# Final sum and output norm: one fetch buffer per token tile, in-place output, relocated gain and scratch buffers

A Trainium2 kernel in raw Bass, reviewed for correctness before it was run.

## The reference

~~~python
import math
import jax, jax.numpy as jnp
from jax import lax
import numpy as np
D_MODEL = 1024
BATCH = 1
SEQ = 1024
DEPTH = 1
DEC_BATCH = 8
DEC_SEQ = 8
PAST_LEN = 8192
PAGE_SIZE = 128
D_MIX = D_MODEL
D_S5 = D_MIX // 2
D_LRU = D_MIX - D_S5
S5_GROUP = 16
S5_GROUPS = D_S5 // S5_GROUP
S5_STATE = 64
LRU_HEADS = 8
LRU_HEAD_DIM = D_LRU // LRU_HEADS
CONV_W = 4
LRU_C = 8.0
N_MEM = 256
XA_HEADS = 4
XA_HEAD_DIM = D_MODEL // XA_HEADS
N_EXPERT_GROUPS = 4
EXPERTS_PER_GROUP = 8
N_EXPERTS = N_EXPERT_GROUPS * EXPERTS_PER_GROUP
TOP_K_IN_GROUP = 2
D_FF_EXPERT = D_MODEL // 4
EPS = 1e-6
kernel_name = "hymba_s5_rglru_hiermoe_step"
def _rmsnorm(x, g):
    xf = x.astype(jnp.float32)
    y = xf * lax.rsqrt(jnp.mean(xf * xf, axis=-1, keepdims=True) + EPS)
    return (y * g.astype(jnp.float32)).astype(x.dtype)
def _complex_diag_combine(e1, e2):
    a1r, a1i, b1r, b1i = e1
    a2r, a2i, b2r, b2i = e2
    return (a2r * a1r - a2i * a1i,
            a2r * a1i + a2i * a1r,
            a2r * b1r - a2i * b1i + b2r,
            a2r * b1i + a2i * b1r + b2i)
def _real_diag_combine(e1, e2):
    a1, b1 = e1
    a2, b2 = e2
    return a2 * a1, a2 * b1 + b2
def _s5(u, h0_re, h0_im, lam_re, lam_im, log_dt, b_re, b_im, c_re, c_im, d_skip, w_glu, b_glu):
    f32 = jnp.float32
    bsz, s, _ = u.shape
    uf = u.astype(f32).reshape(bsz, s, S5_GROUPS, S5_GROUP)
    lr = lam_re.astype(f32)
    li = lam_im.astype(f32)
    dt = jnp.exp(log_dt.astype(f32))[:, None]
    mag = jnp.exp(lr * dt)
    ab_re = mag * jnp.cos(li * dt)
    ab_im = mag * jnp.sin(li * dt)
    den = lr * lr + li * li
    nr = ab_re - 1.0
    f_re = (nr * lr + ab_im * li) / den
    f_im = (ab_im * lr - nr * li) / den
    br = b_re.astype(f32)
    bi = b_im.astype(f32)
    bb_re = f_re[..., None] * br - f_im[..., None] * bi
    bb_im = f_re[..., None] * bi + f_im[..., None] * br
    bu_re = jnp.einsum("bsgc,gnc->bsgn", uf, bb_re)
    bu_im = jnp.einsum("bsgc,gnc->bsgn", uf, bb_im)
    h0r = h0_re.astype(f32)
    h0i = h0_im.astype(f32)
    bu_re = bu_re.at[:, 0].add(ab_re * h0r - ab_im * h0i)
    bu_im = bu_im.at[:, 0].add(ab_re * h0i + ab_im * h0r)
    a_re = jnp.broadcast_to(ab_re, bu_re.shape)
    a_im = jnp.broadcast_to(ab_im, bu_im.shape)
    _, _, h_re, h_im = lax.associative_scan(_complex_diag_combine, (a_re, a_im, bu_re, bu_im), axis=1)
    y = (jnp.einsum("bsgn,gcn->bsgc", h_re, c_re.astype(f32))
         - jnp.einsum("bsgn,gcn->bsgc", h_im, c_im.astype(f32))
         + d_skip.astype(f32) * uf)
    y = jax.nn.gelu(y.reshape(bsz, s, D_S5)).astype(u.dtype)
    out = y * jax.nn.sigmoid(y @ w_glu + b_glu)
    return out, h_re[:, -1], h_im[:, -1]
def _rglru(xb, gb, h0, conv_buf, conv_w, conv_b, w_a, b_a, w_x, b_x, lam):
    f32 = jnp.float32
    bsz, s, _ = xb.shape
    xp = jnp.concatenate([conv_buf.astype(xb.dtype), xb], axis=1)
    xc = conv_b + xp[:, 0:s] * conv_w[0]
    for k in range(1, CONV_W):
        xc = xc + xp[:, k:k + s] * conv_w[k]
    new_buf = xp[:, s:]
    xcf = xc.astype(f32)
    xh = xcf.reshape(bsz, s, LRU_HEADS, LRU_HEAD_DIM)
    r = jax.nn.sigmoid(jnp.einsum("bshi,hij->bshj", xh, w_a.astype(f32)) + b_a.astype(f32)).reshape(bsz, s, D_LRU)
    ig = jax.nn.sigmoid(jnp.einsum("bshi,hij->bshj", xh, w_x.astype(f32)) + b_x.astype(f32)).reshape(bsz, s, D_LRU)
    log_a = -LRU_C * r * jax.nn.softplus(-lam.astype(f32))
    a = jnp.exp(log_a)
    b = jnp.sqrt(-jnp.expm1(2.0 * log_a)) * (ig * xcf)
    b = b.at[:, 0].add(a[:, 0] * h0.astype(f32))
    _, h = lax.associative_scan(_real_diag_combine, (a, b), axis=1)
    y = (h * jax.nn.gelu(gb.astype(f32))).astype(xb.dtype)
    return y, h[:, -1], new_buf
def _mem_kv(mem, g_mem, w_k, w_v):
    bsz = mem.shape[0]
    m = _rmsnorm(mem, g_mem)
    k = (m @ w_k).reshape(bsz, N_MEM, XA_HEADS, XA_HEAD_DIM)
    v = (m @ w_v).reshape(bsz, N_MEM, XA_HEADS, XA_HEAD_DIM)
    return k, v
def _cross_attend(x, mem_k, mem_v, g, w_q, w_o):
    bsz, s, _ = x.shape
    h = _rmsnorm(x, g)
    q = (h @ w_q).reshape(bsz, s, XA_HEADS, XA_HEAD_DIM).astype(jnp.float32)
    sc = jnp.einsum("bshd,bmhd->bhsm", q, mem_k.astype(jnp.float32)) * (XA_HEAD_DIM ** -0.5)
    p = jax.nn.softmax(sc, axis=-1)
    o = jnp.einsum("bhsm,bmhd->bshd", p, mem_v.astype(jnp.float32)).reshape(bsz, s, D_MODEL)
    return o.astype(x.dtype) @ w_o
def _hier_moe(x, g, w_group, w_expert, w_gate, w_up, w_down):
    f32 = jnp.float32
    bsz, s, _ = x.shape
    hf = _rmsnorm(x, g).reshape(bsz * s, D_MODEL)
    lg = (hf @ w_group).astype(f32)
    pg = jax.nn.softmax(lg, axis=-1)
    _, gsel = lax.top_k(lg, 1)
    g_onehot = jax.nn.one_hot(gsel[:, 0], N_EXPERT_GROUPS, dtype=f32)
    pg_sel = jnp.sum(pg * g_onehot, axis=-1, keepdims=True)
    le = (hf @ w_expert).astype(f32).reshape(-1, N_EXPERT_GROUPS, EXPERTS_PER_GROUP)
    le_sel = jnp.einsum("tge,tg->te", le, g_onehot)
    top_v, top_i = lax.top_k(le_sel, TOP_K_IN_GROUP)
    gate_w = jax.nn.softmax(top_v, axis=-1) * pg_sel
    expert_id = gsel * EXPERTS_PER_GROUP + top_i
    combine = jnp.sum(jax.nn.one_hot(expert_id, N_EXPERTS, dtype=f32) * gate_w[..., None], axis=1)
    act = jax.nn.silu(jnp.einsum("td,edf->tef", hf, w_gate)) * jnp.einsum("td,edf->tef", hf, w_up)
    out = jnp.einsum("tef,efd->td", act * combine[..., None].astype(act.dtype), w_down)
    return out.reshape(bsz, s, D_MODEL).astype(x.dtype)
def _layer(x, mem_k, mem_v, s5_re, s5_im, lru_h, lru_conv, w):
    h = _rmsnorm(x, w["g_mix"])
    proj = h @ w["w_in"]
    u_s5 = proj[..., :D_S5]
    x_lru = proj[..., D_S5:D_S5 + D_LRU]
    g_lru = proj[..., D_S5 + D_LRU:]
    y_s5, s5_re_n, s5_im_n = _s5(u_s5, s5_re, s5_im, w["s5_lam_re"], w["s5_lam_im"], w["s5_log_dt"],
                                 w["s5_b_re"], w["s5_b_im"], w["s5_c_re"], w["s5_c_im"], w["s5_d"],
                                 w["s5_w_glu"], w["s5_b_glu"])
    y_lru, lru_h_n, lru_conv_n = _rglru(x_lru, g_lru, lru_h, lru_conv, w["lru_conv_w"], w["lru_conv_b"],
                                        w["lru_w_a"], w["lru_b_a"], w["lru_w_x"], w["lru_b_x"], w["lru_lam"])
    x = x + jnp.concatenate([y_s5, y_lru], axis=-1) @ w["w_out"]
    x = x + _cross_attend(x, mem_k, mem_v, w["g_xa"], w["xa_w_q"], w["xa_w_o"])
    x = x + _hier_moe(x, w["g_moe"], w["moe_w_group"], w["moe_w_expert"], w["moe_w_gate"], w["moe_w_up"], w["moe_w_down"])
    return x, s5_re_n, s5_im_n, lru_h_n, lru_conv_n
def setup_inputs(seed: int = 0) -> dict:
    key = jax.random.key(seed)
    ks = iter(jax.random.split(key, 64))
    f32 = jnp.float32
    L = DEPTH
    def nrm(shape, scale):
        return scale * jax.random.normal(next(ks), shape, f32)
    n_idx = jnp.arange(S5_STATE, dtype=f32)
    a_c = jax.random.uniform(next(ks), (L, D_LRU), f32, 0.9, 0.999)
    a_base = a_c ** (1.0 / LRU_C)
    return {
        "x_prompt": nrm((BATCH, SEQ, D_MODEL), 1.0),
        "x_sample": nrm((DEC_BATCH, DEC_SEQ, D_MODEL), 1.0),
        "mem_prompt": nrm((BATCH, N_MEM, D_MODEL), 1.0),
        "cache_mem_k": nrm((L, DEC_BATCH, N_MEM, XA_HEADS, XA_HEAD_DIM), 1.0),
        "cache_mem_v": nrm((L, DEC_BATCH, N_MEM, XA_HEADS, XA_HEAD_DIM), 1.0),
        "state_s5_re": nrm((L, DEC_BATCH, S5_GROUPS, S5_STATE), 0.3),
        "state_s5_im": nrm((L, DEC_BATCH, S5_GROUPS, S5_STATE), 0.3),
        "state_lru_h": nrm((L, DEC_BATCH, D_LRU), 0.5),
        "state_lru_conv": nrm((L, DEC_BATCH, CONV_W - 1, D_LRU), 1.0),
        "g_mix": 1.0 + nrm((L, D_MODEL), 0.02),
        "w_in": nrm((L, D_MODEL, D_S5 + 2 * D_LRU), D_MODEL ** -0.5),
        "s5_lam_re": -0.5 + nrm((L, S5_GROUPS, S5_STATE), 0.01),
        "s5_lam_im": math.pi * n_idx + nrm((L, S5_GROUPS, S5_STATE), 0.01),
        "s5_log_dt": jax.random.uniform(next(ks), (L, S5_GROUPS), f32, math.log(1e-3), math.log(1e-1)),
        "s5_b_re": nrm((L, S5_GROUPS, S5_STATE, S5_GROUP), (2 * S5_GROUP) ** -0.5),
        "s5_b_im": nrm((L, S5_GROUPS, S5_STATE, S5_GROUP), (2 * S5_GROUP) ** -0.5),
        "s5_c_re": nrm((L, S5_GROUPS, S5_GROUP, S5_STATE), (2 * S5_STATE) ** -0.5),
        "s5_c_im": nrm((L, S5_GROUPS, S5_GROUP, S5_STATE), (2 * S5_STATE) ** -0.5),
        "s5_d": nrm((L, S5_GROUPS, S5_GROUP), 1.0),
        "s5_w_glu": nrm((L, D_S5, D_S5), D_S5 ** -0.5),
        "s5_b_glu": nrm((L, D_S5), 0.02),
        "lru_conv_w": nrm((L, CONV_W, D_LRU), CONV_W ** -0.5),
        "lru_conv_b": nrm((L, D_LRU), 0.02),
        "lru_w_a": nrm((L, LRU_HEADS, LRU_HEAD_DIM, LRU_HEAD_DIM), LRU_HEAD_DIM ** -0.5),
        "lru_b_a": nrm((L, LRU_HEADS, LRU_HEAD_DIM), 0.02),
        "lru_w_x": nrm((L, LRU_HEADS, LRU_HEAD_DIM, LRU_HEAD_DIM), LRU_HEAD_DIM ** -0.5),
        "lru_b_x": nrm((L, LRU_HEADS, LRU_HEAD_DIM), 0.02),
        "lru_lam": jnp.log(a_base) - jnp.log1p(-a_base),
        "w_out": nrm((L, D_MIX, D_MODEL), D_MIX ** -0.5),
        "g_xa": 1.0 + nrm((L, D_MODEL), 0.02),
        "g_mem": 1.0 + nrm((L, D_MODEL), 0.02),
        "xa_w_q": nrm((L, D_MODEL, D_MODEL), D_MODEL ** -0.5),
        "xa_w_k": nrm((L, D_MODEL, D_MODEL), D_MODEL ** -0.5),
        "xa_w_v": nrm((L, D_MODEL, D_MODEL), D_MODEL ** -0.5),
        "xa_w_o": nrm((L, D_MODEL, D_MODEL), D_MODEL ** -0.5),
        "g_moe": 1.0 + nrm((L, D_MODEL), 0.02),
        "moe_w_group": nrm((L, D_MODEL, N_EXPERT_GROUPS), D_MODEL ** -0.5),
        "moe_w_expert": nrm((L, D_MODEL, N_EXPERTS), D_MODEL ** -0.5),
        "moe_w_gate": nrm((L, N_EXPERTS, D_MODEL, D_FF_EXPERT), D_MODEL ** -0.5),
        "moe_w_up": nrm((L, N_EXPERTS, D_MODEL, D_FF_EXPERT), D_MODEL ** -0.5),
        "moe_w_down": nrm((L, N_EXPERTS, D_FF_EXPERT, D_MODEL), D_FF_EXPERT ** -0.5),
        "g_final": 1.0 + nrm((D_MODEL,), 0.02),
    }
def reference(x_prompt, x_sample, mem_prompt, cache_mem_k, cache_mem_v, state_s5_re, state_s5_im,
              state_lru_h, state_lru_conv, g_mix, w_in, s5_lam_re, s5_lam_im, s5_log_dt, s5_b_re, s5_b_im,
              s5_c_re, s5_c_im, s5_d, s5_w_glu, s5_b_glu, lru_conv_w, lru_conv_b, lru_w_a, lru_b_a, lru_w_x,
              lru_b_x, lru_lam, w_out, g_xa, g_mem, xa_w_q, xa_w_k, xa_w_v, xa_w_o, g_moe, moe_w_group,
              moe_w_expert, moe_w_gate, moe_w_up, moe_w_down, g_final):
    f32 = jnp.float32
    xp = x_prompt
    xs = x_sample
    mk_p, mv_p = [], []
    s5r_p, s5i_p, lh_p, lc_p = [], [], [], []
    s5r_s, s5i_s, lh_s, lc_s = [], [], [], []
    for l in range(DEPTH):
        w = {
            "g_mix": g_mix[l], "w_in": w_in[l],
            "s5_lam_re": s5_lam_re[l], "s5_lam_im": s5_lam_im[l], "s5_log_dt": s5_log_dt[l],
            "s5_b_re": s5_b_re[l], "s5_b_im": s5_b_im[l], "s5_c_re": s5_c_re[l], "s5_c_im": s5_c_im[l],
            "s5_d": s5_d[l], "s5_w_glu": s5_w_glu[l], "s5_b_glu": s5_b_glu[l],
            "lru_conv_w": lru_conv_w[l], "lru_conv_b": lru_conv_b[l], "lru_w_a": lru_w_a[l],
            "lru_b_a": lru_b_a[l], "lru_w_x": lru_w_x[l], "lru_b_x": lru_b_x[l], "lru_lam": lru_lam[l],
            "w_out": w_out[l], "g_xa": g_xa[l], "xa_w_q": xa_w_q[l], "xa_w_o": xa_w_o[l],
            "g_moe": g_moe[l], "moe_w_group": moe_w_group[l], "moe_w_expert": moe_w_expert[l],
            "moe_w_gate": moe_w_gate[l], "moe_w_up": moe_w_up[l], "moe_w_down": moe_w_down[l],
        }
        mk, mv = _mem_kv(mem_prompt, g_mem[l], xa_w_k[l], xa_w_v[l])
        zr = jnp.zeros((BATCH, S5_GROUPS, S5_STATE), f32)
        zh = jnp.zeros((BATCH, D_LRU), f32)
        zc = jnp.zeros((BATCH, CONV_W - 1, D_LRU), xp.dtype)
        xp, a1, a2, a3, a4 = _layer(xp, mk, mv, zr, zr, zh, zc, w)
        mk_p.append(mk)
        mv_p.append(mv)
        s5r_p.append(a1)
        s5i_p.append(a2)
        lh_p.append(a3)
        lc_p.append(a4)
        xs, b1, b2, b3, b4 = _layer(xs, cache_mem_k[l], cache_mem_v[l], state_s5_re[l], state_s5_im[l],
                                    state_lru_h[l], state_lru_conv[l], w)
        s5r_s.append(b1)
        s5i_s.append(b2)
        lh_s.append(b3)
        lc_s.append(b4)
    y_prompt = _rmsnorm(xp, g_final)
    y_sample = _rmsnorm(xs, g_final)
    return (y_prompt, y_sample,
            jnp.stack(mk_p), jnp.stack(mv_p),
            jnp.stack(s5r_p), jnp.stack(s5i_p), jnp.stack(lh_p), jnp.stack(lc_p),
            jnp.stack(s5r_s), jnp.stack(s5i_s), jnp.stack(lh_s), jnp.stack(lc_s))
_drawn_inputs = setup_inputs
def setup_inputs(seed=0):
    import zlib
    import numpy as np
    out = dict(_drawn_inputs(seed))
    spreads = {}
    factors = {'s5_lam_re': 17.917,
     's5_b_glu': 7.094,
     'lru_b_a': 8.0,
     'lru_b_x': 8.0,
     'g_xa': 5.526,
     'g_mem': 2.76,
     'g_final': 8.353,
     'g_moe': 2.685}
    for name, (base, spread) in spreads.items():
        noise = np.random.default_rng([zlib.crc32(name.encode()), seed]).standard_normal(out[name].shape)
        drawn = base * np.exp(spread * noise) if base else spread * noise
        out[name] = __import__('jax').numpy.asarray(drawn.astype(out[name].dtype))
    for name, factor in factors.items():
        out[name] = (out[name] * factor).astype(out[name].dtype)
    return out
~~~

## The kernel before

This version passed the check below.

Parts that the change does not touch are left out, as marked.

~~~python
import math
from contextlib import ExitStack
import concourse.bass as bass
from concourse import mybir
D = 1024
P = 128
KD = D // P
SEQ = 1024
NB, DS = 8, 8
TOK = SEQ + NB * DS
NT = (TOK + P - 1) // P
ROWS = [min(P, TOK - i * P) for i in range(NT)]
CHUNKS = [(0, 368), (368, 360), (728, 360)]
DH = 512
CT = DH // P
GRP, GC, GN = 32, 16, 64
GP = GRP // 2
L = 8
CK = SEQ // L
CS = CK + NB
NM = 256
MT = NM // P
XH, XD = 4, 256
NG, NE, FF = 4, 32, 256
CAP, QT = 96, 32
NR = NE * CAP // P
XT = 22
GUB, DNB, XGB = 5, 4, 3
EPS = 1e-6
TWO_PI = 2.0 * math.pi
PI_HI, PI_MID = 6.28125, 1.9350051879882812e-03
PI_LO = TWO_PI - PI_HI - PI_MID
ROUND = 12582912.0
VECS = [("g_mix", 8), ("g_mem", 8), ("g_xa", 8), ("g_moe", 8), ("s5_b_glu", 4), ("s5_d", 4),
        ("lru_conv_w", 16), ("lru_conv_b", 4), ("lru_b_a", 4), ("lru_b_x", 4), ("lru_lam", 4),
        ("state_lru_h", 32)]
COL, _at = {}, 0
for _n, _k in VECS:
    COL[_n] = _at
    _at += _k
NVEC = _at
SEMS = """x_in0 x_in1 x_in2 x_in3 m_in0 m_in1 par_in lam_in bnat_in state_in gate_w_in win_in0 win_in1 wkv_in0 wkv_in1
wkv_in2 glu_in u_out u_in y_out0 y_out1 y_in0 y_in1 mk_out mm_ok mstd_ok klag_out t_in tp_full tp_free ta_full ta_free ma_full ma_free md_full md_free act_own
dve_own pool_own ident_ok std_ok xn_ok dt_ok ang_ok trig_ok scal_ok gnat_ok h_ok klag_ok wab_zero t_zero
small_ok par_ok spx_ok xc_ok te_ok sqrt_arg sq_ok ylru_ok end_ok hs_ok ydc_ok yg_ok lru_ends kv_out small_out
ut_in ys5_ok wout_in wq_in wo_in x_res0 x_res1 x_res2 sq2_ok xn2_ok xn2_st0 xn2_st1 mx_ok pn_ok smx_ok
spn_ok cache_in0 cache_in1 cache_in2 wr_in consts_ok lg_ok gexp_ok edif_ok eexp_ok a_ok r48_ok ro_ok ctl_ok
idx_ok gu_in0 gu_in1 gu_in2 gu_in3 gu_in4 dn_in0 dn_in1 dn_in2 dn_in3 gmp_in xg_clear xg_in0 xg_in1 xg_in2 t_full t_free gu_full silu_ok prod_ok
ht_full htm_ok d_full ya_ok yd_done y_st0 y_st1 x_go xw_in xg_in xt_full xt_free xgu_full xsilu_ok xprod_ok
xht_full xhtm_ok xd_full xya_ok xyd_ok xy_st f_in0 f_in1 f_in2 gf_in f_sum f_std f_out f_st0 f_st1 f_st2
fin_x"""
def hybrid_layer(nc, I, O, W):
    f32, i32, u32 = mybir.dt.float32, mybir.dt.int32, mybir.dt.uint32
    ALU, ACT, AX = mybir.AluOpType, mybir.ActivationFunctionType, mybir.AxisListType
    MUL, ADD, SUB = ALU.mult, ALU.add, ALU.subtract
    ctx = ExitStack()
    with ctx:
        def sb(name, shape, dt=f32):
            return ctx.enter_context(nc.sbuf_tensor(name, shape, dt))
        sem = {n: ctx.enter_context(nc.semaphore(n)) for n in SEMS.split()}
        bank = [ctx.enter_context(nc.psum_tensor(f"bank{b}", [P, 512], f32)) for b in range(8)]
        ident = sb("ident", [P, P])
        par = sb("par", [P, 232])
        convst = par[:, 136:232].rearrange("p (s k c) -> p s k c", s=NB, k=3)
        rstd = sb("rstd", [P, 12])
        ssq = sb("ssq", [P, 12])
        m4sp, m8sp, spt = sb("m4sp", [P, 4]), sb("m8sp", [P, 4]), sb("spt", [P, 24])
        zero1 = sb("zero1", [P, 2])
        sp7 = sb("sp7", [P, 7, GP])
        pw = sb("pw", [P, 2, L + 1, GP])
        h0t = sb("h0t", [P, 2, NB, GP])
        fin = sb("fin", [P, 2, NB, GP])
        finp = sb("finp", [P, 2, GP])
        lh = sb("lh", [P, 1 + NB, CT])
        lc = sb("lc", [P, 1 + NB, 3, CT])
        rank_a = sb("arena", [P, 50960])
        def reg(at, *shape):
            n = 1
            for s in shape:
                n *= s
            ap = rank_a[:, at:at + n]
            if len(shape) == 1:
                return ap
            names = "abcdef"[:len(shape)]
            return ap.rearrange(f"p ({' '.join(names)}) -> p {' '.join(names)}", **dict(zip(names, shape)))
        R_KT, R_V, R_HT, R_UT, R_GL, R_XL = 0, 2048, 4096, 12800, 17152, 21504
        R_H, R_G, R_WA, R_WB, R_UC, R_TMP = 25964, 30572, 34668, 38764, 43116, 47468
        kt, vv = reg(R_KT, KD, NM), reg(R_V, MT, D)
        ht = reg(R_HT, KD, TOK)
        ut, gl = reg(R_UT, CT, TOK), reg(R_GL, CT, TOK)
        XLW = 3 + SEQ + NB * (3 + DS)
        xl = reg(R_XL, CT, XLW)
# ... lines 93 to 96 left out
        KQ = 256
# ... lines 98 to 100 left out
        XR = 4
# ... lines 102 to 109 left out
        GH = 8
# ... lines 111 to 114 left out
        uch = reg(R_UC, GRP, CS)
        xc = reg(R_WB, CT, TOK)
        lru_w = [[reg(a + 1088 * s, TOK) for s in range(3)] for a in (R_XL, R_WA + 256)]
        cost, sint = reg(R_KT, GP, CK), reg(R_V, GP, CK)
        st = reg(R_UT, 2, GP, CS)
        wglu = reg(R_TMP + 288, CT, DH)
        rot_flat = reg(R_TMP + 288, 2 * GH * CK)
        rot1, rot2 = reg(R_TMP + 288, GH, CK), reg(R_TMP + 1312, GH, CK)
        yd = reg(R_G, CT, TOK)
        sig = [reg(38912 + 408 * s, 408) for s in range(2)]
        wab = reg(R_TMP + 2336, 2, CT, P)
# ... lines 126 to 133 left out
        TP, TA, MA, MD = (0, 1), (6, 7), (2, 3), (4, 5)
        stin = [q16[:, 0, :], q16[:, 1, :]]
        TAY = (6, 7, 4, 5)
        xl_t = reg(R_HT + 8448, 2 * P)
        s5_t = reg(R_WA + 3520, 4, P)
        TSPLIT = [(0, 3), (3, 6), (6, 8)]
# ... lines 140 to 144 left out
        HT_READY = [tile_fills((c0 + w - 1) // P) for c0, w in CHUNKS]
        G_TP0 = tile_fills(NT - 1) + 4
        TP_MEM = G_TP0 + 8
        TP_K = TP_MEM + 2 * MT
# ... lines 149 to 151 left out
        MA_Q = MA_KV + 12 + 24
        MA_PV = MA_Q
        MA_R = MA_PV + 16 + NB + NT
        TP_XA = TP_K + 4 + 2
        TP_P = TP_XA + 2 * NT
        TP_M = TP_P + 16 + 5 * NB
        Y_TA0 = 8
        R_E2 = R_XL + NT * D
        xres = reg(R_XL, NT, D)
        wout = reg(R_HT, KD, D)
        h2 = reg(50960 - KD * TOK, KD, TOK)
        wq = reg(R_E2, KD, D)
        wo = reg(R_UT, KD, D)
        qq = ht
        xns = [reg(R_E2 + 8192 + D * s, D) for s in range(2)]
        squares2, squares3 = reg(R_E2 + 8192 + 2320, D), reg(R_E2 + 6144, D)
        cache = [reg(a, 2, MT, D) for a in (R_UT, R_UT + 4096, R_E2 + 4096)]
        CSLOT = [0, 1, 2, 0, 1, 2, 0, 2]
        PV_DONE = [MA_PV + 3 * b + 5 for b in range(7)] + [MA_PV + 16 + NB]
        prob = [reg(R_E2 + 8192 + 1024 * s, 4, NM) for s in range(2)]
        ptr = reg(R_E2 + 8192 + 2048, MT, 512)
        ktb = reg(R_E2, KD, NM)
        probs = [reg(R_E2 + 2048 + NM * s, NM) for s in range(2)]
        pts = reg(R_E2 + 2560, MT, P)
        smx, srs = sb("smx", [P, 16]), sb("srs", [P, 16])
        wr = sb("wr", [P, KD, NG + NE])
        wcomb = sb("wcomb", [P, NT, 2])
        idxg, idxs = sb("idxg", [P, 48], u32), sb("idxs", [P, 48], u32)
        gcol = sb("gcol", [P, 2], u32)
        ctl = sb("ctl", [1, 24], i32)
        gmp = sb("gmp", [P, KD])
        ones, tri, iota = (reg(R_UT + KD * D + P * j, P) for j in range(3))
        val = reg(R_UT + KD * D + 3 * P, NT, 2)
        lg = reg(12288, NT, NG + NE)
        R_M = 50960 - KD * TOK
        xgt = [reg(R_M + 1024 * s, KD, P) for s in range(2)]
        hsil = [reg(R_M + 2048 + FF * s, FF) for s in range(2)]
        hpr = [reg(R_M + 2560 + FF * s, FF) for s in range(2)]
        htr = [reg(R_M + 3072 + FF * s, 2, P) for s in range(2)]
        yst = [reg(R_M + 3584 + D * s, D) for s in range(2)]
        R_R = R_M + 5632
        le, oh = reg(R_R, NT, NE), reg(R_R + 288, NT, 2, NE)
        r48 = reg(R_R, NT, 2, 48)
        aa, ac, otmp = reg(R_R + 864, NT, NE), reg(R_R + 1152, NT, NE), reg(R_R + 1440, NT, 2, NE)
        m8, i8f, g8 = reg(R_R + 2016, NT, 8), reg(R_R + 2088, NT, 8), reg(R_R + 2160, NT, 8)
        i8 = i8f.bitcast(u32)
        sm = reg(R_R + 2232, 16, 2 * NT)
        cnt = reg(R_R + 2520, 4, NE)
        ovf = reg(R_R + 2648, 24)
        ovt = reg(R_M + 2048, XT, NE)
        ro = [reg(R_M + 3584 + 256 * s, 2, P) for s in range(8)]
        gu = [reg(a, 2, KD, FF) for a in (0, 4096, 8192, R_UT, R_UT + 4096)]
        dn = [reg(R_E2 + 2048 * s, 2, D) for s in range(4)]
        xg = [reg(R_E2 + 8192 + D * s, D) for s in range(3)]
        fy = [reg(2048 * s, 2, D) for s in range(3)]
        fo = [reg(6144 + D * s, D) for s in range(3)]
        gfin, squaresf = reg(9216, D), reg(10240, D)
        SLOTS = NR + XT
        cm = lambda j: sm[:, j, :]
        block = ctx.enter_context(nc.Block())
        @block.sync
        def _(sp):
            def load_x(n):
                if n >= XR:
                    sp.wait_ge(sem["tp_full"], tile_fills(n - XR))
                sp.dma_start(xst[n % XR][0:ROWS[n], :], I["x"][n * P:n * P + ROWS[n], :]).then_inc(sem[f"x_in{n % XR}"], 16)
            def load_win(slot, c0):
                sp.dma_start(win[slot][:, :, :], I["w_in"][:, c0:c0 + 512].rearrange("(k p) n -> p k n", p=P)).then_inc(sem[f"win_in{slot}"], 16)
            for n in range(3):
                load_x(n)
            load_win(0, 0)
            for n in range(3, 6):
                load_x(n)
            load_win(1, DH)
            for n in range(6, NT):
                load_x(n)
            sp.wait_ge(sem["ma_free"], MA_U)
            sp.dma_start(W["u"].rearrange("(k p) t -> p k t", p=P), ut[:, :, :]).then_inc(sem["u_out"], 16)
            sp.wait_ge(sem["ma_full"], MA_U)
            load_win(0, 2 * DH)
            sp.wait_ge(sem["u_out"], 16)
            for t in range(L):
                sp.dma_start(uch[16 * (L - 1 - t):16 * (L - t), :, :], W["u"].rearrange("(g c) (t k) -> t c g k", c=GC, t=L)[t]).then_inc(sem["u_in"], 16)
            sp.wait_ge(sem["wab_zero"], 1)
            for a, w in enumerate(("w_a", "w_x")):
                for h in range(2):
                    sp.dma_start(wab[64 * h:64 * h + 64, a, :, 64 * h:64 * h + 64], I[w][h]).then_inc(sem["gate_w_in"], 16)
            sp.wait_ge(sem["t_zero"], 1)
            sp.wait_ge(sem["klag_out"], 16)
            for s in range(L):
# ... lines 242 to 258 left out
            for g in range(2):
                sp.dma_start(xres[:, 4 * g:4 * g + 4, :], I["x"][512 * g:512 * g + 512, :].rearrange("(i p) d -> p i d", p=P)).then_inc(sem[f"x_res{g}"], 16)
            sp.wait_ge(sem["ma_full"], MA_KV)
            sp.dma_start(wout[:, :, :], I["w_out"].rearrange("(k p) n -> p k n", p=P)).then_inc(sem["wout_in"], 16)
            sp.wait_ge(sem["ma_full"], MA_KV + 12)
            sp.dma_start(xres[0:ROWS[8], 8, :], I["x"][SEQ:TOK, :]).then_inc(sem["x_res2"], 16)
            sp.wait_ge(sem["small_ok"], 2)
            ends = xl_t
# ... lines 267 to 302 left out
            sp.wait_ge(sem["ma_full"], MA_PV + 16 + NB)
            sp.wait_ge(sem["ma_free"], MA_PV + 16 + NB)
            sp.wait_ge(sem["kv_out"], 16)
            for e in range(3):
                load_gu(e, e, sem[f"gu_in{e}"])
                load_dn(e, e, sem[f"dn_in{e}"])
            for i in range(NT):
                sp.wait_ge(sem["xn2_ok"], NT + i + 1)
                sp.dma_start(W["xn"][i * P:i * P + ROWS[i], :], xns[i % 2][0:ROWS[i], :]).then_inc(sem[f"xn2_st{i % 2}"], 16)
            sp.wait_ge(sem["md_full"], 4 * NT)
            load_gu(3, 3, sem["gu_in3"])
            load_gu(4, 4, sem["gu_in4"])
            sp.wait_ge(sem["sq2_ok"], 2 * NT)
            load_dn(3, 3, sem["dn_in3"])
            for j in range(NR + 1):
                for e in range(NE - GUB):
                    if (3 * e + 2) // 4 == j:
                        sp.wait_ge(sem["gu_full"], j + 1)
                        load_gu(e + GUB, e % GUB, sem[f"gu_in{e % GUB}"])
                for e in range(NE - DNB):
                    if (3 * e + 2) // 4 == j - 1:
                        sp.wait_ge(sem["d_full"], j)
                        load_dn(e + DNB, e % DNB, sem[f"dn_in{e % DNB}"])
            sp.wait_ge(sem["ctl_ok"], 1)
            with sp.If(sp.value_load(ctl[0:1, XT:XT + 1], min_val=0, max_val=XT) > 0):
                with sp.Fori(0, XT) as i:
                    sp.wait_ge(sem["x_go"], i + 1)
                    ev = sp.value_load(ctl[0:1, bass.ds(i, 1)], min_val=0, max_val=NE - 1)
                    load_gu(ev, 0, sem["xw_in"])
                    load_dn(ev, 0, sem["xw_in"])
            sp.wait_ge(sem["gu_full"], NR)
            sp.dma_start(gfin[:, :], I["g_final"].to_broadcast([P, D])).then_inc(sem["gf_in"], 16)
            sp.wait_ge(sem["fin_x"], 1)
            for i in range(NT + 2):
                if i < NT:
                    r = ROWS[i]
                    if i >= 3:
                        sp.wait_ge(sem["f_sum"], i - 2)
                    for c in range(2):
                        sp.dma_start(fy[i % 3][0:r, c, :], W["moe"][c * TOK + i * P:c * TOK + i * P + r, :]).then_inc(sem[f"f_in{i % 3}"], 16)
                if i >= 2:
                    o = i - 2
                    sp.wait_ge(sem["f_out"], o + 1)
                    dst = O["y_p"][o * P:o * P + P, :] if o < 8 else O["y_s"]
                    sp.dma_start(dst, fo[o % 3][0:ROWS[o], :]).then_inc(sem[f"f_st{o % 3}"], 16)
            for o in range(3):
                sp.wait_ge(sem[f"f_st{o}"], 48)
        @block.gpsimd
        def _(pool):
            nc.gpsimd.memset(ident[:, :], 0.0).then_inc(sem["pool_own"], 1)
            pool.wait_ge(sem["pool_own"], 1)
            nc.gpsimd.affine_select(out=ident[:, :], in_=ident[:, :], compare_op=ALU.not_equal, fill=1.0, base=0,
                                    pattern=[[-1, P]], channel_multiplier=1).then_inc(sem["pool_own"], 1)
            nc.gpsimd.memset(zero1[:, 0:1], 0.0).then_inc(sem["pool_own"], 1)
            nc.gpsimd.memset(zero1[:, 1:2], EPS).then_inc(sem["pool_own"], 1)
            pool.wait_ge(sem["pool_own"], 4)
            nc.gpsimd.memset(par[:, 104:136], 0.0).then_inc(sem["ident_ok"], 1)
            nc.gpsimd.memset(wab[:, :, :, :], 0.0).then_inc(sem["wab_zero"], 1)
            for ri in range(2):
                pool.dma_start(bnat[:, ri, :, :], I["b"][ri]).then_inc(sem["bnat_in"], 16)
                for j in range(4):
                    for l in range(2):
                        pool.dma_start(craw[:, ri, j, 64 * l:64 * l + 64], I["c"][ri][j * P:j * P + P, :]).then_inc(sem["bnat_in"], 16)
            pool.wait_ge(sem["par_ok"], 1)
            for ri in range(2):
                pool.dma_start(stin[ri], I["state_s5"][ri]).then_inc(sem["state_in"], 16)
            pool.wait_ge(sem["klag_ok"], 8)
            pool.dma_start(W["klag"].rearrange("c (g n) -> c g n", g=GRP), klag[0:16, :, :, :].rearrange("c a b n -> c (a b) n")).then_inc(sem["klag_out"], 16)
            pool.wait_ge(sem["ma_full"], MA_S)
            nc.gpsimd.memset(tmat[:, :, :], 0.0).then_inc(sem["t_zero"], 1)
            pool.wait_ge(sem["end_ok"], 1)
            for m in range(MT):
                pool.dma_start(memr[m][:, :], I["mem"][m * P:m * P + P, :]).then_inc(sem[f"m_in{m}"], 16)
            def load_kv(q):
                src = I["wk"] if q < 4 else I["wv"]
                c0 = KQ * (q % 4)
                pool.dma_start(wkv[q % 3][:, :, :], src[:, c0:c0 + KQ].rearrange("(k p) n -> p k n", p=P)).then_inc(sem[f"wkv_in{q % 3}"], 16)
            def store_k(h):
# ... lines 381 to 397 left out
            nc.gpsimd.iota(iota[:, :], pattern=[[1, P]], base=0, channel_multiplier=0, allow_small_or_imprecise_dtypes=True).then_inc(sem["pool_own"], 1)
            nc.gpsimd.iota(val[:, :, :], pattern=[[P, NT], [TOK, 2]], base=1, channel_multiplier=1, allow_small_or_imprecise_dtypes=True).then_inc(sem["pool_own"], 1)
            pool.wait_ge(sem["pool_own"], 8)
            nc.gpsimd.affine_select(out=tri[:, :], in_=tri[:, :], compare_op=ALU.is_gt, fill=0.0, base=0, pattern=[[1, P]],
                                    channel_multiplier=-1).then_inc(sem["pool_own"], 1)
            pool.wait_ge(sem["pool_own"], 9)
            nc.gpsimd.memset(val[ROWS[8]:P, NT - 1, :], 0.0).then_inc(sem["pool_own"], 1)
            pool.wait_ge(sem["pool_own"], 10)
            pool.wait_ge(sem["ma_full"], MA_PV + 16 + NB)
# ... lines 407 to 414 left out
            def fetch(slot, b, done):
                nc.gpsimd.indirect_dma_start(out=xg[b][:, :], out_offset=None, in_=W["xn"],
                                             in_offset=bass.IndirectOffsetOnAxis(ap=idxg[:, slot:slot + 1], axis=0),
                                             bounds_check=TOK - 1, oob_is_err=False).then_inc(sem[done], 16)
            def store(slot, b, done):
                nc.gpsimd.indirect_dma_start(out=W["moe"], out_offset=bass.IndirectOffsetOnAxis(ap=idxs[:, slot:slot + 1], axis=0),
                                             in_=yst[b % 2][:, :], in_offset=None,
                                             bounds_check=2 * TOK - 1, oob_is_err=False).then_inc(sem[done], 16)
            for j in range(XGB):
                fetch(j, j, f"xg_in{j}")
# ... lines 425 to 437 left out
            with pool.If(pool.value_load(ctl[0:1, XT:XT + 1], min_val=0, max_val=XT) > 0):
                for x in range(XT):
                    nc.gpsimd.tensor_copy(gcol[:, 0:1], idxg[:, 0:1]).then_inc(sem["x_go"], 1)
                    pool.wait_ge(sem["x_go"], x + 1)
                    fetch(NR + x, 0, "xg_in")
                    pool.wait_ge(sem["xya_ok"], x + 1)
                    pool.wait_ge(sem["xyd_ok"], x + 1)
                    store(NR + x, 0, "xy_st")
                    pool.wait_ge(sem["xy_st"], (x + 1) * 16)
            nc.gpsimd.tensor_copy(gcol[:, 1:2], idxg[:, 0:1]).then_inc(sem["fin_x"], 1)
        @block.tensor
        def _(pe):
# ... lines 450 to 467 left out
            def norm_t(n):
                pe.wait_ge(sem["xn_ok"], n + 1)
                tile_t(xst[n % XR], ROWS[n])
            def memory(q):
                pe.wait_ge(sem[f"wkv_in{q % 3}"], 16 * (q // 3 + 1))
# ... lines 473 to 608 left out
            def resid(i, lhs, w):
                if i == 0:
                    pe.wait_ge(sem[w[1]], w[2])
                for nh in range(2):
                    b = claim(MD, md, "md_free")
                    for k in range(KD):
                        last = nc.tensor.matmul(b[0:ROWS[i], :], lhs(k, i), w[0][:, k, nh * 512:nh * 512 + 512], start=k == 0, stop=k == KD - 1)
                    last.then_inc(sem["md_full"], 1)
            def norm2_t(i, done):
                pe.wait_ge(sem["xn2_ok"], done + i + 1)
                r = ROWS[i]
                for hf in range(2):
                    b = claim(TP, tp, "tp_free")
# ... lines 622 to 634 left out
            for i in range(NT):
                resid(i, lambda k, i: (ut if k < CT else gl)[:, k % CT, i * P:i * P + ROWS[i]], (wout, "wout_in", 16))
                if i >= 1:
                    norm2_t(i - 1, 0)
# ... lines 639 to 802 left out
            with pe.If(pe.value_load(ctl[0:1, XT:XT + 1], min_val=0, max_val=XT) > 0):
                with pe.Fori(0, XT) as i:
# ... lines 805 to 811 left out
                    prod_t(0, "xht_full")
                    pe.wait_ge(sem["xhtm_ok"], i + 1)
                    for nh in range(2):
                        for k in range(2):
                            last = nc.tensor.matmul(bank[4 + nh][:, :], htr[0][:, k, :], dn[0][:, k, nh * 512:nh * 512 + 512], start=k == 0, stop=k == 1)
                    last.then_inc(sem["xd_full"], 1)
        @block.scalar
        def _(act):
# ... lines 820 to 827 left out
            for src, dst in ((I["lam_re"], q16[0:GP, 2, :]), (I["lam_im"], q16[0:GP, 3, :]), (I["log_dt"], ptmp[0:GP, 256:258])):
                act.dma_start(dst, src).then_inc(sem["lam_in"], 16)
            act.wait_ge(sem["ident_ok"], 1)
            def square(n):
                r = ROWS[n]
                act.wait_ge(sem[f"x_in{n % XR}"], 16 * (n // XR + 1))
                link(nc.scalar.activation(squares[0:r, :], xst[n % XR][0:r, :], ACT.Square, accum_out=ssq[0:r, n:n + 1]))
                nc.scalar.activation(rstd[0:r, n:n + 1], ssq[0:r, n:n + 1], ACT.Sqrt, scale=1.0 / D, bias=zero1[0:r, 1:2]).then_inc(sem["std_ok"], 1)
            def drain(ring, count, full, out, w, func, free, **kw):
                n = count.next()
                act.wait_ge(sem[full], n + 1)
                nc.scalar.activation(out, bank[ring[n % 2]][0:out.shape[0], 0:w] if isinstance(w, int) else w(bank[ring[n % 2]]), func, **kw).then_inc(sem[free], 1)
            def drain_u(ci, m):
                c0, w = CHUNKS[ci]
# ... lines 842 to 896 left out
            for m in range(MT):
                act.wait_ge(sem[f"m_in{m}"], 16)
                link(nc.scalar.activation(squares_m[:, :], memr[m][:, :], ACT.Square, accum_out=ssq[:, 9 + m:10 + m]))
                nc.scalar.activation(rstd[:, 9 + m:10 + m], ssq[:, 9 + m:10 + m], ACT.Sqrt, scale=1.0 / D, bias=zero1[:, 1:2]).then_inc(sem["mstd_ok"], 1)
            def lru_gates(c):
                tr, ti, ts_ = lru_w[c % 2]
# ... lines 903 to 940 left out
            def square2(i, done, squares_):
                r = ROWS[i]
                act.wait_ge(sem["md_free"], 2 * done + 2 * i + 2)
                link(nc.scalar.activation(squares_[0:r, :], xres[0:r, i, :], ACT.Square, accum_out=ssq[0:r, i:i + 1]))
                nc.scalar.activation(rstd[0:r, i:i + 1], ssq[0:r, i:i + 1], ACT.Sqrt, scale=1.0 / D, bias=zero1[0:r, 1:2]).then_inc(sem["sq2_ok"], 1)
            for i in range(NT):
                square2(i, 0, squares2)
# ... lines 948 to 950 left out
            def exps(s):
                for j in range(2):
                    act.wait_ge(sem["mx_ok"], 2 * s + j + 1)
                    if s >= 2 and j == 0:
                        act.wait_ge(sem["tp_full"], TP_P + 2 + (7 * (s - 2) - 1 if s > 2 else 0))
                    n = ta.next()
                    for t in range(2):
# ... lines 958 to 1012 left out
            with act.If(act.value_load(ctl[0:1, XT:XT + 1], min_val=0, max_val=XT) > 0):
                with act.Fori(0, XT) as i:
                    act.wait_ge(sem["xgu_full"], i + 1)
                    silu(0, "xsilu_ok")
                    act.wait_ge(sem["xht_full"], i + 1)
                    prod_copy(0, "xhtm_ok")
                    act.wait_ge(sem["xd_full"], i + 1)
                    y_first(0, "xya_ok")
            for i in range(NT):
                r = ROWS[i]
                act.wait_ge(sem["f_sum"], i + 1)
                link(nc.scalar.activation(squaresf[0:r, :], xres[0:r, i, :], ACT.Square, accum_out=ssq[0:r, i:i + 1]))
                nc.scalar.activation(rstd[0:r, i:i + 1], ssq[0:r, i:i + 1], ACT.Sqrt, scale=1.0 / D, bias=zero1[0:r, 1:2]).then_inc(sem["f_std"], 1)
        @block.vector
        def _(dve):
            own = Count()
            tp, md = Count(), Count()
            V = nc.vector
# ... lines 1031 to 1052 left out
            def xn(n):
                r = ROWS[n]
                dve.wait_ge(sem["std_ok"], n + 1)
                link(V.reciprocal(rstd[0:r, n:n + 1], rstd[0:r, n:n + 1]))
                V.tensor_scalar(xst[n % XR][0:r, :], xst[n % XR][0:r, :], rstd[0:r, n:n + 1], None, MUL).then_inc(sem["xn_ok"], 1)
            def gain(cols, r, out_cols):
                for hf in range(2):
# ... lines 1060 to 1230 left out
            def mem_norm(m):
                dve.wait_ge(sem["mstd_ok"], m + 1)
                link(V.reciprocal(rstd[:, 9 + m:10 + m], rstd[:, 9 + m:10 + m]))
                V.tensor_scalar(memr[m][:, :], memr[m][:, :], rstd[:, 9 + m:10 + m], None, MUL).then_inc(sem["mm_ok"], 1)
            for m in range(MT):
                mem_norm(m)
# ... lines 1237 to 1293 left out
            def resid(i, done):
                r = ROWS[i]
                if done == 0:
                    dve.wait_ge(sem[f"x_res{i // 4}"], 16)
                for nh in range(2):
                    n = md.next()
                    dve.wait_ge(sem["md_full"], n + 1)
                    xs_ = xres[0:r, i, nh * 512:nh * 512 + 512]
                    V.tensor_tensor(xs_, xs_, bank[MD[n % 2]][0:r, :], ADD).then_inc(sem["md_free"], 1)
                dve.wait_ge(sem["sq2_ok"], done + i + 1)
                link(V.reciprocal(rstd[0:r, i:i + 1], rstd[0:r, i:i + 1]))
                if i >= 2:
                    dve.wait_ge(sem["tp_full"], (TP_M if done else TP_XA) + 2 * (i - 1))
                    if done:
                        dve.wait_ge(sem[f"xn2_st{i % 2}"], 16 * (i // 2))
                if done:
                    V.tensor_scalar(xns[i % 2][0:r, :].rearrange("p (k q) -> p q k", k=KD), xres[0:r, i, :].rearrange("p (q k) -> p q k", k=KD),
                                    rstd[0:r, i:i + 1], None, MUL).then_inc(sem["xn2_ok"], 1)
                else:
                    V.tensor_scalar(xns[i % 2][0:r, :], xres[0:r, i, :], rstd[0:r, i:i + 1], None, MUL).then_inc(sem["xn2_ok"], 1)
            def gain2(i, cols):
                gain(cols, ROWS[i], lambda hf: h2[:, 4 * hf:4 * hf + 4, i * P:i * P + ROWS[i]])
            for i in range(NT):
                resid(i, 0)
# ... lines 1318 to 1375 left out
            NEG = -3.0e38
# ... lines 1377 to 1395 left out
            link(V.tensor_tensor(flat(oh[:, :, :, :]), iota[:, 0:NE].unsqueeze(1).to_broadcast([P, 2 * NT, NE]),
                                 cm(4).unsqueeze(2).to_broadcast([P, 2 * NT, NE]), ALU.is_equal))
            link(V.memset(oh[ROWS[8]:P, NT - 1, :, :], 0.0))
            link(V.tensor_tensor(aa[:, :, :], oh[:, :, 0, :], oh[:, :, 1, :], ADD))
            link(V.tensor_copy(ac[:, 0, :], aa[:, 0, :]))
# ... lines 1401 to 1407 left out
            link(V.tensor_tensor(pgs, pgs, cm(6)[:, 0:NT], MUL))
            link(V.reciprocal(wcomb[:, :, 0], pgs))
            link(V.tensor_tensor(wcomb[:, :, 1], wcomb[:, :, 0], cm(1)[:, 0:NT], MUL))
            n = md.next()
            dve.wait_ge(sem["md_full"], n + 1)
# ... lines 1413 to 1449 left out
            link(V.tensor_tensor(v_, v_, w_, ADD))
            link(V.tensor_scalar(w_, v_, float(TOK), float(-TOK), ALU.is_ge, MUL))
            link(V.tensor_tensor(w_, v_, w_, ADD))
            link(V.tensor_copy(idxs[:, :], v_))
# ... lines 1454 to 1464 left out
                                    gmp[:, 4 * hf:4 * hf + 4].unsqueeze(2).to_broadcast([P, 4, P]), MUL).then_inc(*done(2 + hf))
            def product(b, done):
                V.tensor_tensor(hpr[b % 2][:, :], hsil[b % 2][:, :], bank[2 + b % 2][:, FF:2 * FF], MUL).then_inc(sem[done], 1)
            def y_second(b, done):
                V.tensor_copy(yst[b % 2][:, 512:1024], bank[5][:, :]).then_inc(sem[done], 1)
            def main_rows(j):
                rows(j, lambda i: (sem["t_full"], j * 2 + (i + 1)) if i < 2 else (sem["t_free"], 1))
            main_rows(0)
            main_rows(1)
            dve.wait_ge(sem["silu_ok"], 1)
            product(0, "prod_ok")
            for j in range(NR):
                if j + 2 < NR:
                    dve.wait_ge(sem["gu_full"], j + 1)
                    main_rows(j + 2)
                if j + 1 < NR:
                    dve.wait_ge(sem["silu_ok"], j + 2)
                    if j >= 1:
                        dve.wait_ge(sem["ht_full"], j)
                    product(j + 1, "prod_ok")
                dve.wait_ge(sem["d_full"], j + 1)
                if j >= 2:
                    dve.wait_ge(sem[f"y_st{j % 2}"], (j // 2) * 16)
                y_second(j, "yd_done")
            with dve.If(dve.value_load(ctl[0:1, XT:XT + 1], min_val=0, max_val=XT) > 0):
                with dve.Fori(0, XT) as i:
                    rows(0, lambda j: (sem["xt_full"], i * 2 + (j + 1)) if j < 2 else (sem["xt_free"], 1))
                    dve.wait_ge(sem["xsilu_ok"], i + 1)
                    product(0, "xprod_ok")
                    dve.wait_ge(sem["xd_full"], i + 1)
                    y_second(0, "xyd_ok")
            def fsum(i):
                r = ROWS[i]
                dve.wait_ge(sem[f"f_in{i % 3}"], 32 * (i // 3 + 1))
                link(V.scalar_tensor_tensor(xres[0:r, i, :], fy[i % 3][0:r, 0, :], wcomb[0:r, i, 0:1], xres[0:r, i, :], MUL, ADD))
                V.scalar_tensor_tensor(xres[0:r, i, :], fy[i % 3][0:r, 1, :], wcomb[0:r, i, 1:2], xres[0:r, i, :], MUL, ADD).then_inc(sem["f_sum"], 1)
            def fout(i):
                r = ROWS[i]
                dve.wait_ge(sem["f_std"], i + 1)
                link(V.reciprocal(rstd[0:r, i:i + 1], rstd[0:r, i:i + 1]))
                if i >= 3:
                    dve.wait_ge(sem[f"f_st{i % 3}"], 16 * (i // 3))
                V.scalar_tensor_tensor(fo[i % 3][0:r, :], xres[0:r, i, :], rstd[0:r, i:i + 1], gfin[0:r, :], MUL, MUL).then_inc(sem["f_out"], 1)
            dve.wait_ge(sem["gf_in"], 16)
            for i in range(NT):
                fsum(i)
                if i >= 1:
                    fout(i - 1)
            fout(NT - 1)
_INS = {"x": (TOK, D), "mem": (NM, D), "wk": (D, D), "wv": (D, D), "w_in": (D, 3 * DH), "w_glu": (DH, DH)}
def kernel(**inputs):
    import numpy as _np
    import concourse.bacc as _bacc
    from concourse import mybir as _mybir
    from concourse.bass_utils import run_bass_kernel_spmd as _run
    f32 = _mybir.dt.float32
    a = {k: _np.ascontiguousarray(v) for k, v in inputs.items()}
    nc = _bacc.Bacc("TRN2", target_bir_lowering=False, num_devices=1)
    arrays = {}
    def dram_in(name, array):
        array = _np.ascontiguousarray(array)
        arrays["in_" + name] = array
        return nc.dram_tensor("in_" + name, array.shape, f32, kind="ExternalInput").ap()
    I = {"x": dram_in("x", _np.concatenate([a["x_prompt"].reshape(SEQ, D), a["x_sample"].reshape(NB * DS, D)])),
         "mem": dram_in("mem", a["mem_prompt"].reshape(NM, D)),
         "wk": dram_in("wk", a["xa_w_k"][0]), "wv": dram_in("wv", a["xa_w_v"][0]), "w_in": dram_in("w_in", a["w_in"][0]),
         "w_glu": dram_in("w_glu", a["s5_w_glu"][0]),
         "lam_re": dram_in("lam_re", a["s5_lam_re"].reshape(GP, P)), "lam_im": dram_in("lam_im", a["s5_lam_im"].reshape(GP, P)),
         "log_dt": dram_in("log_dt", a["s5_log_dt"].reshape(GP, 2)),
         "b": [dram_in("b_" + r, a["s5_b_" + r].reshape(GP, P, GC)).rearrange("g p c -> p g c") for r in ("re", "im")],
         "c": [dram_in("c_" + r, a["s5_c_" + r].reshape(GRP * GC, GN)) for r in ("re", "im")],
         "state_s5": [dram_in("state_s5_" + r, a["state_s5_" + r].reshape(NB * GP, P)) for r in ("re", "im")],
         "state_lru_conv": dram_in("state_lru_conv", a["state_lru_conv"].reshape(NB * 3 * CT, P)),
         "w_q": dram_in("w_q", a["xa_w_q"][0]), "w_o": dram_in("w_o", a["xa_w_o"][0]), "w_out": dram_in("w_out", a["w_out"][0]),
         "ck": dram_in("ck", a["cache_mem_k"].reshape(NB * NM, D)), "cv": dram_in("cv", a["cache_mem_v"].reshape(NB * NM, D)),
         "w_group": dram_in("w_group", a["moe_w_group"][0]), "w_expert": dram_in("w_expert", a["moe_w_expert"][0]),
# ... lines 1541 to 1544 left out
    for key, name in (("w_a", "lru_w_a"), ("w_x", "lru_w_x")):
        v = dram_in(name, a[name].reshape(CT, 2, 64, 64))
        I[key] = [v[:, h, :, :].rearrange("c i j -> i c j") for h in range(2)]
    shapes = [("y_p", (1, SEQ, D)), ("y_s", (NB, DS, D)), ("mem_k", (1, 1, NM, XH, XD)), ("mem_v", (1, 1, NM, XH, XD)),
              ("s5_re_p", (1, 1, GRP, GN)), ("s5_im_p", (1, 1, GRP, GN)), ("lru_h_p", (1, 1, DH)), ("lru_c_p", (1, 1, 3, DH)),
              ("s5_re_s", (1, NB, GRP, GN)), ("s5_im_s", (1, NB, GRP, GN)), ("lru_h_s", (1, NB, DH)), ("lru_c_s", (1, NB, 3, DH))]
    flat = {"y_p": (SEQ, D), "y_s": (NB * DS, D), "mem_k": (NM, D), "mem_v": (NM, D), "s5_re_p": (GP, P), "s5_im_p": (GP, P),
            "lru_h_p": (CT, P), "lru_c_p": (3 * CT, P), "s5_re_s": (NB * GP, P), "s5_im_s": (NB * GP, P),
            "lru_h_s": (NB * CT, P), "lru_c_s": (NB * 3 * CT, P)}
    O = {n: nc.dram_tensor("out_" + n, flat[n], f32, kind="ExternalOutput").ap() for n, _ in shapes}
    O["s5_p"], O["s5_s"] = [O["s5_re_p"], O["s5_im_p"]], [O["s5_re_s"], O["s5_im_s"]]
    W = {n: nc.dram_tensor("work_" + n, s, f32, kind="Internal").ap()
         for n, s in (("u", (DH, TOK)), ("y", (DH, TOK)), ("klag", (GC, GRP * P)), ("kt", (P, KD * NM)), ("xn", (TOK, D)), ("moe", (2 * TOK, D)))}
    hybrid_layer(nc, I, O, W)
    r = _run(nc, [arrays], core_ids=[0])
    return tuple(r.results[0]["out_" + n].reshape(s) for n, s in shapes)
~~~

## The change

The closing phase adds the two expert outputs of each token to the residual, normalises the result and stores it. The change gives each of the nine token tiles its own `fy` buffer and its own `f_in` semaphore, so every fetch from `W["moe"]` can be issued at once instead of through a ring of three. The normalised result is written in place into `xres` and stored from there, so the `fo` ring and its store-completion waits disappear. `gfin` and `squaresf` move out of the low arena to make room for the longer `fy` list.

~~~diff
--- before.py
+++ after.py
@@ -46,9 +46,9 @@
 ut_in ys5_ok wout_in wq_in wo_in x_res0 x_res1 x_res2 sq2_ok xn2_ok xn2_st0 xn2_st1 mx_ok pn_ok smx_ok
 spn_ok cache_in0 cache_in1 cache_in2 wr_in consts_ok lg_ok gexp_ok edif_ok eexp_ok a_ok r48_ok ro_ok ctl_ok
 idx_ok gu_in0 gu_in1 gu_in2 gu_in3 gu_in4 dn_in0 dn_in1 dn_in2 dn_in3 gmp_in xg_clear xg_in0 xg_in1 xg_in2 t_full t_free gu_full silu_ok prod_ok
 ht_full htm_ok d_full ya_ok yd_done y_st0 y_st1 x_go xw_in xg_in xt_full xt_free xgu_full xsilu_ok xprod_ok
-xht_full xhtm_ok xd_full xya_ok xyd_ok xy_st f_in0 f_in1 f_in2 gf_in f_sum f_std f_out f_st0 f_st1 f_st2
+xht_full xhtm_ok xd_full xya_ok xyd_ok xy_st f_in0 f_in1 f_in2 f_in3 f_in4 f_in5 f_in6 f_in7 f_in8 gf_in f_sum f_std f_out f_st0 f_st1 f_st2
 fin_x"""
 def hybrid_layer(nc, I, O, W):
     f32, i32, u32 = mybir.dt.float32, mybir.dt.int32, mybir.dt.uint32
     ALU, ACT, AX = mybir.AluOpType, mybir.ActivationFunctionType, mybir.AxisListType
@@ -202,11 +202,10 @@
         ro = [reg(R_M + 3584 + 256 * s, 2, P) for s in range(8)]
         gu = [reg(a, 2, KD, FF) for a in (0, 4096, 8192, R_UT, R_UT + 4096)]
         dn = [reg(R_E2 + 2048 * s, 2, D) for s in range(4)]
         xg = [reg(R_E2 + 8192 + D * s, D) for s in range(3)]
-        fy = [reg(2048 * s, 2, D) for s in range(3)]
-        fo = [reg(6144 + D * s, D) for s in range(3)]
-        gfin, squaresf = reg(9216, D), reg(10240, D)
+        fy = [reg(2048 * s, 2, D) for s in range(NT)]
+        gfin, squaresf = reg(R_E2 + 7168, D), reg(R_E2 + 8192, D)
         SLOTS = NR + XT
         cm = lambda j: sm[:, j, :]
         block = ctx.enter_context(nc.Block())
         @block.sync
@@ -332,20 +331,16 @@
                     load_dn(ev, 0, sem["xw_in"])
             sp.wait_ge(sem["gu_full"], NR)
             sp.dma_start(gfin[:, :], I["g_final"].to_broadcast([P, D])).then_inc(sem["gf_in"], 16)
             sp.wait_ge(sem["fin_x"], 1)
-            for i in range(NT + 2):
-                if i < NT:
-                    r = ROWS[i]
-                    if i >= 3:
-                        sp.wait_ge(sem["f_sum"], i - 2)
-                    for c in range(2):
-                        sp.dma_start(fy[i % 3][0:r, c, :], W["moe"][c * TOK + i * P:c * TOK + i * P + r, :]).then_inc(sem[f"f_in{i % 3}"], 16)
-                if i >= 2:
-                    o = i - 2
-                    sp.wait_ge(sem["f_out"], o + 1)
-                    dst = O["y_p"][o * P:o * P + P, :] if o < 8 else O["y_s"]
-                    sp.dma_start(dst, fo[o % 3][0:ROWS[o], :]).then_inc(sem[f"f_st{o % 3}"], 16)
+            for i in range(NT):
+                r = ROWS[i]
+                for c in range(2):
+                    sp.dma_start(fy[i][0:r, c, :], W["moe"][c * TOK + i * P:c * TOK + i * P + r, :]).then_inc(sem[f"f_in{i}"], 16)
+            for o in range(NT):
+                sp.wait_ge(sem["f_out"], o + 1)
+                dst = O["y_p"][o * P:o * P + P, :] if o < 8 else O["y_s"]
+                sp.dma_start(dst, xres[0:ROWS[o], o, :]).then_inc(sem[f"f_st{o % 3}"], 16)
             for o in range(3):
                 sp.wait_ge(sem[f"f_st{o}"], 48)
         @block.gpsimd
         def _(pool):
@@ -1494,18 +1489,16 @@
                     dve.wait_ge(sem["xd_full"], i + 1)
                     y_second(0, "xyd_ok")
             def fsum(i):
                 r = ROWS[i]
-                dve.wait_ge(sem[f"f_in{i % 3}"], 32 * (i // 3 + 1))
-                link(V.scalar_tensor_tensor(xres[0:r, i, :], fy[i % 3][0:r, 0, :], wcomb[0:r, i, 0:1], xres[0:r, i, :], MUL, ADD))
-                V.scalar_tensor_tensor(xres[0:r, i, :], fy[i % 3][0:r, 1, :], wcomb[0:r, i, 1:2], xres[0:r, i, :], MUL, ADD).then_inc(sem["f_sum"], 1)
+                dve.wait_ge(sem[f"f_in{i}"], 32)
+                link(V.scalar_tensor_tensor(xres[0:r, i, :], fy[i][0:r, 0, :], wcomb[0:r, i, 0:1], xres[0:r, i, :], MUL, ADD))
+                V.scalar_tensor_tensor(xres[0:r, i, :], fy[i][0:r, 1, :], wcomb[0:r, i, 1:2], xres[0:r, i, :], MUL, ADD).then_inc(sem["f_sum"], 1)
             def fout(i):
                 r = ROWS[i]
                 dve.wait_ge(sem["f_std"], i + 1)
                 link(V.reciprocal(rstd[0:r, i:i + 1], rstd[0:r, i:i + 1]))
-                if i >= 3:
-                    dve.wait_ge(sem[f"f_st{i % 3}"], 16 * (i // 3))
-                V.scalar_tensor_tensor(fo[i % 3][0:r, :], xres[0:r, i, :], rstd[0:r, i:i + 1], gfin[0:r, :], MUL, MUL).then_inc(sem["f_out"], 1)
+                V.scalar_tensor_tensor(xres[0:r, i, :], xres[0:r, i, :], rstd[0:r, i:i + 1], gfin[0:r, :], MUL, MUL).then_inc(sem["f_out"], 1)
             dve.wait_ge(sem["gf_in"], 16)
             for i in range(NT):
                 fsum(i)
                 if i >= 1:
~~~

## The check

The check is the build for the chip, then a run in the instruction-level simulator with its race detector on. The run must end, and the outputs must be finite and agree with the reference within bounds. The ways it can end:

A. it passes
B. a data race: two accesses to the same memory (SBUF, PSUM or DRAM) that nothing orders, a PSUM bank conflict among them
C. a semaphore race: a wait that different increments can meet, or an increment or clear that is not ordered with a wait and can change what the wait sees
D. deadlock or hang: instructions wait on each other for ever, whether the build finds the cycle, the simulator stops, or the run times out
E. NaN or inf turns up in an output or on the way
F. wrong values: finite, but they differ from the reference by more than the check allows
G. a read of memory that was never written or still holds another tile's data, or an access out of bounds
H. the build refuses the kernel: no space, an operand or instruction that the hardware rules do not allow, or a check of the builder such as low-precision accumulation
I. the chip stops the program with an error

## The review, before the run

**Addresses.** `R_E2 = 21504 + 9·1024 = 30720`.
- `xres` is 21504..30720.
- `gu` covers 0..12288 and 12800..20992.
- `dn[s]` starts at 30720 + 2048·s, so `dn[3]` is 36864..38912.
- `xg[0]` is 38912..39936.
- The new `fy` covers 0..18432, `gfin` 37888..38912 and `squaresf` 38912..39936.

So `gfin` is exactly `dn[3][:, 1, :]`, the second contraction half of a down-projection weight slot.

**gfin, the least trusted place.** Its load is still guarded only by `sp.wait_ge(sem["gu_full"], NR)`. That guard fitted the old address, 9216..10240, inside `gu[2]`: once the last gate/up matmul has finished, nobody reads `gu`. The new address lies in `dn`, which is read one stage later.

NR = 32·96/128 = 24. Expert 31 owns rows 2976..3071, all in row tile 23. Its weights come from `load_dn(e + DNB, e % DNB, ...)` with e = 27, which is slot 3. The down matmul of tile 23 therefore reads `dn[3]`, including k = 1.

That matmul cannot run before `gu_full` reaches 24. It needs tile 23's silu, product, transposes and the copies of the transposes first. The wait therefore admits the `gfin` DMA before the read it must follow.

Sync's other waits do not help. The last `load_dn` has (3·27+2)//4 = 20, so sync waits only for `d_full` ≥ 21; it never waits for 24. `fin_x` would cover it, but that wait comes after the `gfin` DMA. Nothing visible orders the expert-31 load into `dn[3]` before the `gfin` write either; both are DMAs from the same queue, and the Trainium skill's page on DMA says that a shared queue does not order writes.

The one escape is the overflow branch. If `ctl[XT]` is positive, sync first waits on `x_go`, which Pool raises after its main-row work, presumably past all the down matmuls. Mean load is 2176/32 = 68 rows per expert against CAP = 96, and the branch always runs 22 serial trips, so it looks meant for rare inputs. Without it the PE read and the `gfin` write are unordered. If nothing flagged that, half of expert 31's down weights could be replaced by `g_final`.

**fy over gu and lg.** The fetches follow `fin_x`. Pool raises it at the end of its stream, and the old code already relied on it for reading `W["moe"]` and overwriting `gu`. By then all gate/up matmuls are done. `lg` at 12288..12612 is long consumed. Safe.

**f_in counts.** Two DMAs of 16 per tile go to a private semaphore, and the wait is 32. Safe, and simpler than the ring.

**In-place xres.** `fsum` writes it, ACT squares it after `f_sum`, and `fout` waits for `f_std` of that tile. `f_std` is raised by the Sqrt that follows the linked Square, so ACT's read is over before the overwrite. Input and output of `scalar_tensor_tensor` are the same pattern, as `fsum` already does. The store waits `f_out` ≥ o+1 and nothing writes that tile later. Safe.

**f_st.** Three stores per semaphore make 48, which is the final wait. The removed wait protected `fo`, which no longer exists.

**squaresf over xg[0].** ACT writes it only after `f_sum`, which is behind `f_in` and `fin_x`. Gather writes and transposes are finished. Safe.

**Semaphores and space.** The list grows from 147 to 153 names. All regions fit in the 50960-element arena.

**Shapes and numerics.** Tile 8 uses 64 rows everywhere. The formula is unchanged and no unwritten rows are read.

Chances: A 11%, B 80%, C 1%, D 1%, E 1%, F 4%, G 1%, H 1%, I 0%.
Forecast: B.

## The result

The version failed with a data race.

~~~text
RaceCondition: Single-core race (core 0)
WRITE(arena) without proper synchronization with prior op WRITE(arena) that updates dn_in3 to 128, but this WRITE only waited on dn_in3 >= 112. Both are SDMA packets (numbered per (queue, engine) ring, over the whole run, in the order their producers registered them): prior is packets on HWDGE queue of SP (qSPDynamicHW) engines 0,1,2,3,4,5,6,7,8,9,10,11,12,13,14,15 (#191 on engine 0); current is packets on HWDGE queue of SP (qSPDynamicHW) engines 0,1,2,3,4,5,6,7,8,9,10,11,12,13,14,15 (#192 on engine 0): same ring (engine 0), but no packet from #191 up to (not including) #192 carries DMB or WB, [cut]
Prior Instruction I-347 :  SP DMACopy wait:S[d_full]>=21 out=[dt.float32@arena_set+36864:[[50960, 128], [1024, 2], [1, 1024]]] in=[dt.float32@in_w_down_set+8126464:[[1024, 128], [131072, 2], [1, 1024]]] queue=qSPDynamicHW mode=Copy oob_is_err=True cce_op=AluOpType.bypass single_packet=False ant_dge_precooked=True  update:S[dn_in3]+=16
Current Instruction I-393 :  SP DMACopy wait:S[gu_full]>=24 out=[dt.float32@arena_set+37888:[[50960, 128], [1, 1024]]] in=[dt.float32@in_g_final_set:[[0, 128], [1, 1024]]] queue=qSPDynamicHW mode=Copy oob_is_err=True cce_op=AluOpType.bypass single_packet=False ant_dge_precooked=True  update:S[gf_in]+=16
~~~

## The repair

A later version passed the same check. Against the failing version:

~~~diff
--- before.py
+++ after.py
@@ -198,19 +198,19 @@
         sm = reg(R_R + 2232, 16, 2 * NT)
         cnt = reg(R_R + 2520, 4, NE)
         ovf = reg(R_R + 2648, 24)
         ovt = reg(R_M + 2048, XT, NE)
         ro = [reg(R_M + 3584 + 256 * s, 2, P) for s in range(8)]
         gu = [reg(a, 2, KD, FF) for a in (0, 4096, 8192, R_UT, R_UT + 4096)]
         dn = [reg(R_E2 + 2048 * s, 2, D) for s in range(4)]
         xg = [reg(R_E2 + 8192 + D * s, D) for s in range(3)]
         fy = [reg(2048 * s, 2, D) for s in range(NT)]
-        gfin, squaresf = reg(R_E2 + 7168, D), reg(R_E2 + 8192, D)
+        gfin, squaresf = reg(18432, D), reg(19456, D)
         SLOTS = NR + XT
         cm = lambda j: sm[:, j, :]
         block = ctx.enter_context(nc.Block())
         @block.sync
         def _(sp):
             def load_x(n):
                 if n >= XR:
                     sp.wait_ge(sem["tp_full"], tile_fills(n - XR))
                 sp.dma_start(xst[n % XR][0:ROWS[n], :], I["x"][n * P:n * P + ROWS[n], :]).then_inc(sem[f"x_in{n % XR}"], 16)
~~~

## Why

**What collided.** The change set `gfin` to `reg(R_E2 + 7168, D)`. With `R_E2 = 30720` that is columns 37888..38912. `dn[3]` is `reg(R_E2 + 2048 * 3, 2, D)`, columns 36864..38912. So `gfin` is exactly `dn[3][:, 1, :]`, and the tool's two output offsets, 36864 and 37888, show the same thing.

**The prior write.** I-347 reads `in_w_down` at offset 8126464 = 31 · 262144, which is expert 31. Slot 3 takes experts 3, 7, 11, 15, 19, 23, 27 and 31. That is eight loads of 16, so expert 31 brings `dn_in3` to 128. Its condition is `(3 * e + 2) // 4 == j - 1` with e = 27. It gives j = 21, which is the printed `S[d_full]>=21`.

**The current write.** I-393 is the `gfin` load. The guard in front of it is `sp.wait_ge(sem["gu_full"], NR)`, with NR = 24.

**Why 112 and not 128.** SP never waits on `dn_in3` in the lines shown. It learns of it only through the tensor engine, which must have waited for a slot before the down matmul that used it. Expert 27 owns rows 2592..2687, inside row tile 20. `d_full` ≥ 21 therefore implies seven loads, 112. The tensor-engine lines are left out, so this step is inferred.

Expert 31 owns rows 2976..3071, all in tile 23. Its down matmul needs the product made from tile 23's gate/up result, so it comes after `gu_full` reaches 24. The guard lets SP go before anyone has confirmed load 31.

**Why the queue does not help.** The tool places the two as packets #191 and #192 of one ring on engine 0, with no barrier bits between them. The Trainium skill's DMA page says likewise that a later DMA on the same engine and queue may write before an earlier one.

**The unreported half.** The down matmul of tile 23 also reads `dn[3]`, and nothing shown orders that read before the `gfin` write. The run stopped at the write against write, so this conflict is argued from the code only.

**The repair.** One line changes. `gfin` moves to 18432..19456 and `squaresf` to 19456..20480. `fy` ends at 18432. `gu[4]` is 16896..20992, so both new places lie in a gate/up slot. The last user of `gu[4]` is expert 29 (29 % 5 = 4), rows 2784..2879, in tiles 21 and 22. Its last gate/up matmul therefore precedes `gu_full` = 24, and that matmul must have waited for the slot's load. The old guard now covers both the last read and the last write of the bytes. The overflow branch loads only slot 0. This cures the race and leaves the early load in place; it is not a silencing of the checker.

**What has nothing to do with it.** The nine `f_in` semaphores, the in-place `xres` output and the removed `fo` ring stand unchanged in the version that passed. The move of `squaresf` off `xg[0]` is on the same line, but no message names it. ACT writes it only behind `f_sum`, hence behind `fin_x`.

**Not settled.** Whether `squaresf` at `R_E2 + 8192` would have passed is not run. Keeping `gfin` in `dn[3]` and waiting for `d_full` ≥ NR before its load looks sufficient, but it is not run. The message does not say whether the overflow branch was taken; it fits a run that skipped it.

## On a chip

Yes, it can do harm: the `gfin` DMA can land before or during the down matmul of tile 23 and replace the second half of expert 31's down weights with `g_final`, and the two DMA writes can also land in either order. The missing write order rests on the Trainium skill's DMA page and the unordered matmul read on the code; no chip run is shown.

## The review in hindsight

The review was right in letter and in place. The deciding step was to turn the new address into numbers, "`gfin` is exactly `dn[3][:, 1, :]`", and then to ask whether the unchanged guard still spoke about the new memory: "That guard fitted the old address". Counting the last `load_dn` to `d_full` ≥ 21 and placing expert 31 in tile 23 left the overflow branch as the one escape, which the review named.

It led with the tensor-engine read of `dn[3]`. The tool stopped first at the other pair, the expert-31 load against the `gfin` load, which the review named in a single sentence: "Nothing visible orders the expert-31 load into `dn[3]` before the `gfin` write either". Both pairs come from the same wrong guard, so this is a matter of weight and not an error.

## What to carry to other kernels

When a buffer moves to another address, read again every wait that guards its first write, because the wait was chosen for the former tenant. Name the new neighbour's last load and last reader, and count whether the wait implies both. A DMA over a slot that an earlier DMA filled must be ordered after it, for example by that DMA's full completion count, seen directly or through a consumer that waited for it; sharing a queue does not order the two writes.
